# A change to a kernel

A Trainium2 kernel in raw Bass. Each change is traced through the code before it is run; then its result is given, and at the end why.

## The inputs

From the reference program:

~~~python
D_MODEL = 1024
BATCH = 1
SEQ = 256
DEPTH = 1
CHUNK = 64
N_META = 16
Q_BLOCK = 128
N_PAD = Q_BLOCK - N_META
PREFIX = N_PAD + N_META
MIX_WIDTH = D_MODEL
RET_HEADS = 4
RET_DV = (MIX_WIDTH // 2) // RET_HEADS
RET_DK = RET_DV // 2
FOX_HEADS = 8
FOX_DH = (MIX_WIDTH // 2) // FOX_HEADS
D_FF = 2816
CONV_W = 3
ROPE_BASE = 10000.0
EPS = 1e-6
NEG = -1e30
RET_QK = RET_HEADS * RET_DK
RET_V = RET_HEADS * RET_DV
FOX_W = FOX_HEADS * FOX_DH
SPLIT_POINTS = (RET_QK, 2 * RET_QK, 2 * RET_QK + RET_V, 2 * RET_QK + 2 * RET_V,
                2 * RET_QK + 2 * RET_V + FOX_W, 2 * RET_QK + 2 * RET_V + 2 * FOX_W,
                2 * RET_QK + 2 * RET_V + 3 * FOX_W)
IN_WIDTH = 2 * RET_QK + 2 * RET_V + 3 * FOX_W + FOX_HEADS
DEPTH_2 = 2
SB_HEADS = 8
SB_HEAD_DIM = 64
SB_WIDTH = SB_HEADS * SB_HEAD_DIM
CONV_CH = D_MODEL // 2
CONV_K = 31
NORM_EPS = 1e-6
LN_EPS = 1e-5
IN_SIZES = [SB_WIDTH, SB_WIDTH, SB_WIDTH, CONV_CH, CONV_CH, D_MODEL, D_MODEL]
def setup_inputs(seed=0):
    out = dict(first_inputs(seed))
    for name, value in second_inputs(seed + 1).items():
        if name != "x":
            out[name + "_2"] = value
    return out
def setup_inputs(seed=0):
    import zlib
    import numpy as np
    out = dict(_drawn_inputs(seed))
    spreads = {}
    factors = {'ret_norm_g': 5.411,
     'ffn_norm_g': 3.419,
     'conv_b': 5.02,
     'conv_b_2': 3.576,
     'conv_ln_b_2': 6.626}
    for name, (base, spread) in spreads.items():
        noise = np.random.default_rng([zlib.crc32(name.encode()), seed]).standard_normal(out[name].shape)
        drawn = base * np.exp(spread * noise) if base else spread * noise
        out[name] = __import__('jax').numpy.asarray(drawn.astype(out[name].dtype))
    for name, factor in factors.items():
        out[name] = (out[name] * factor).astype(out[name].dtype)
    return out
~~~

## The kernel

This version passes the check below. Parts that the changes do not touch are left out, as marked.

~~~python
from collections import namedtuple
from contextlib import ExitStack
import numpy as np
import concourse.bass as bass
from concourse import mybir
F32 = mybir.dt.float32
F32R = mybir.dt.float32r
ALU = mybir.AluOpType
ACT = mybir.ActivationFunctionType
P = 128
D = 1024
DC = D // P
SEQ, META = 256, 16
T = META + SEQ
FF = 2816
FC = FF // P
LAYERS = 2
RET_H, RET_DK, RET_DV, CHUNK = 4, 64, 128, 64
FOX_H, FOX_DH = 8, 64
SB_H, SB_DH = 8, 64
CONV_W, CONV_K = 3, 31
CC = 4
T_A, T_B = META - CONV_W + 1, META
HALF_D = D // 2
G_FIRST_LAST = 3 + 3 * LAYERS
LAST_SLABS, LAST_HALF = FC, FC // 2
# ... lines 27 to 57 left out
BLK = [(0, 128), (128, 256), (256, 272)]
SB_AT = [16, 288, 0]
SBW, SB_SEG = 432, 144
FOX_A, FOX_B, FOX_W = slice(0, P), slice(P, 3 * P), 3 * P
FOX_MASK = FOX_W + T
FOX_LO = slice(32, 32 + FOX_H)
RET_FROM = [0, 80, 208]
RET_AT = [0, 272, 464]
RETW = 528
# ... lines 67 to 76 left out
PRM_G = 0
PRM_RETG = 80
PRM_WFF = PRM_RETG + RET_H
PRM_CW1 = PRM_WFF + DC * FOX_H
PRM_CB1 = PRM_CW1 + FC * CONV_W
PRM_CW2 = PRM_CB1 + FC
PRM_CB2 = PRM_CW2 + LAYERS * CC * CONV_K
PRM_LNG = PRM_CB2 + LAYERS * CC
PRM_LNB = PRM_LNG + LAYERS * CC
# ... lines 86 to 94 stand in the diff
SC1["ff"] = (SC1["decay"][0], T)
SC1["fe"] = (SC1["decay"][0] + T, T)
SC1["fm"] = (SC1["decay"][0] + 2 * T, T)
SC1_CONST = SC1["prob"][0]
# ... lines 99 to 143 left out
FORGET, TURN_V = 2, 5
FOX_AT = [6, 8, 10, 12, 14]
FOX_PAIRS, TAIL = 4, 4
# ... lines 147 to 152 stand in the diff
def build(nc, hT, meta2, w8, w11, fbias, prm_d, cst1_d, cst_d, gain_d, out_d):
    ctx = ExitStack()
    with ctx:
        def sb(name, shape, dt=F32):
            return ctx.enter_context(nc.sbuf_tensor(name, shape, dt))
        def sem(name):
            return ctx.enter_context(nc.semaphore(name))
# ... lines 160 to 169 left out
        proj = sb("proj", [P, 24, T])
# ... lines 171 to 183 left out
        rinv = sb("rinv", [P, T])
        gmix = sb("gmix", [P, 2 * DC])
        ones = cst[:, 0:P]
        ident = cst[:, P:2 * P]
        signs = proj[:, RG:RG + 4, :].rearrange("p c t -> p (c t)")[:, 0:2 * P + SBW]
        minus_later, minus_ones, hide = signs[:, 0:P], signs[:, P:2 * P], signs[:, 2 * P:]
        def s1(name):
            a, n = SC1[name]
            return scr[:, a:a + n]
# ... lines 193 to 199 stand in the diff
        prob, probT, decay_a = (s1(x).rearrange("p (b n) -> p b n", b=2) for x in ("prob", "probT", "decay"))
        prob_tail = s1("prob")[:, 0:T]
        qz = s1("qz").rearrange("p (c n) -> p c n", c=CC)
        decay_b = proj[:, RET_DECAY:RET_DECAY + 4, :].rearrange("p c t -> p (c t)")[:, 0:2 * RETW].rearrange("p (b n) -> p b n", b=2)
        decays = [decay_a, decay_b]
        vT2 = [s1("prob")[:, 0:3 * P], s1("prob")[:, 3 * P:], s1("qz")[:, 0:3 * P], s1("lf")]
# ... lines 206 to 213 stand in the diff
        keep, attn = (s2(x).rearrange("p (b n) -> p b n", b=2) for x in ("keep", "attn"))
        keep_hi, keep_lo = (ax[:, k, SPARE_KEEP:SPARE_KEEP + 4, :].rearrange("p c t -> p (c t)")[:, 0:2 * SBW]
                            .rearrange("p (b n) -> p b n", b=2) for k in range(2))
# ... lines 217 to 220 left out
        flat = proj[:, :, :].rearrange("p c t -> p (c t)")
# ... lines 222 to 227 left out
        W = [ctx.enter_context(nc.psum_tensor(f"W{i}", [P, 512], F32)) for i in range(4)]
        XP = ctx.enter_context(nc.psum_tensor("XP", [P, 2, 512], F32))
        XQ = ctx.enter_context(nc.psum_tensor("XQ", [P, 2, 512], F32))
        X = [XP[:, 0, :], XP[:, 1, :], XQ[:, 0, :], XQ[:, 1, :]]
        fox_out = XQ[:, :, FOX_W:]
        tail_out = XQ[:, 1, FOX_W:].rearrange("p (c h q) -> p c h q", c=CC, h=2)
        raw_landed = [sem(f"raw_landed{j}") for j in range(4)]
        hi_ready = [sem(f"hi_ready{j}") for j in range(4)]
        lo_ready = [sem(f"lo_ready{j}") for j in range(4)]
        mm_done = sem("mm_done")
        evac_done = sem("evac_done")
        xh_ready, xl_ready = sem("xh_ready"), sem("xl_ready")
        sq_ready, acc_done = sem("sq_ready"), sem("acc_done")
        acc_zero = sem("acc_zero")
        stat_mm, sqrt_ready, r_ready = (sem(x) for x in ("stat_mm", "sqrt_ready", "r_ready"))
        conv_ready, act_ready = sem("conv_ready"), sem("act_ready")
        prod_ready = sem("prod_ready")
        ah_ready, al_ready = sem("ah_ready"), sem("al_ready")
        cv_first, cv_step = sem("cv_first"), sem("cv_step")
        zero_set, warm_set, rest_zero = sem("zero_set"), sem("warm_set"), sem("rest_zero")
        half_landed = sem("half_landed")
        hi_first, lo_first = sem("hi_first"), sem("lo_first")
        h_landed = [sem(f"h_landed{i}") for i in range(DC // 2)]
# ... lines 251 to 264 stand in the diff
                             "rsqrt_ready", "rn_step", "rg_ready", "ro_ready", "ro_hi", "ro_lo"))
        gain_step, gain_ready = sem("gain_step"), sem("gain_ready")
        fin_zero, fin_sq, fin_add, fin_mm, fin_sqrt, fin_ready, fin_h = (
            sem(x) for x in ("fin_zero", "fin_sq", "fin_add", "fin_mm", "fin_sqrt", "fin_ready", "fin_h"))
        meta_sq, meta_sum, meta_h, meta_hi, meta_lo = (
            sem(x) for x in ("meta_sq", "meta_sum", "meta_h", "meta_hi", "meta_lo"))
        wo_half, minus_ready = sem("wo_half"), sem("minus_ready")
        ln_high, ln_low = sem("ln_high"), sem("ln_low")
        sum_hi, sum_lo = sem("sum_hi"), sem("sum_lo")
        glu_sig, u_ready, conv_step = (sem(x) for x in ("glu_sig", "u_ready", "conv_step"))
        v2_mm, v2_ready = sem("v2_mm"), sem("v2_ready")
        z_mm, soft_step, keep_ready, cum_mm, attn_ready, o_mm, o_hi, o_lo, hide_ready, tap_first, keep_high, keep_low = (
            sem(x) for x in ("z_mm", "soft_step", "keep_ready", "cum_mm", "attn_ready", "o_mm", "o_hi", "o_lo",
                             "hide_ready", "tap_first", "keep_high", "keep_low"))
        ln_step, ln_sum, ln_mm, ln_cent, ln_sq, ln_sqrt, ln_rcp, ln_norm, ln_silu, s_hi, s_lo = (
            sem(x) for x in ("ln_step", "ln_sum", "ln_mm", "ln_cent", "ln_sq", "ln_sqrt", "ln_rcp", "ln_norm",
                             "ln_silu", "s_hi", "s_lo"))
        sig_ready, mix_ready, mix_hi, mix_lo = (
            sem(x) for x in ("sig_ready", "mix_ready", "mix_hi", "mix_lo"))
        h_turned, h_moved = sem("h_turned"), sem("h_moved")
        tok_mm, tok_res, tok_sq, pre_ready, tok_gain, tok_root, tok_ready, out_vector, out_scalar, out_sent = (
            sem(x) for x in ("tok_mm", "tok_res", "tok_sq", "pre_ready", "tok_gain", "tok_root", "tok_ready", "out_vector",
# ... lines 287 to 289 left out
            return DC * p
        def first_square(m):
            return (X[0], X[1], W[3])[m % 3][:, 0:T]
# ... lines 293 to 299 stand in the diff
            at = (0, 0, 3 * P, T)[hd]
            return X[hd][0:T - 2 * P, at:at + 64]
        POOL_ALL, SHARED, POOL_NONE = (0, 1, 2, 3), (0, 2), ()
# ... lines 303 to 308 left out
        UP1, WO1, DOWN1 = x_places(T_A, T_B), a_places(T_A), (d_places(T_B), SHARED)
# ... lines 310 to 404 left out
        def _(pool):
            def lo(g, j, place):
                pool.wait_ge(hi_ready[j], g + 1)
                pool.tensor_tensor(low(j, place), packed(j, place), high(j, place).bitcast(F32),
                                   ALU.subtract).then_inc(lo_ready[j], 1)
# ... lines 410 to 416 left out
                    lo(g, j, UP[0][j])
            def slab_lo(s):
# ... lines 419 to 424 stand in the diff
            pool.wait_ge(gate_step, 1)
            pool.tensor_tensor(wffr[:, 1, :], wff, wffr[:, 0, :].bitcast(F32), ALU.subtract).then_inc(gate_step, 1)
            for s in range(2, 6):
                slab_lo(s)
            pool.wait_ge(ff_step, 2)
            slab_lo(6)
            pool.wait_ge(cst_landed, 32)
            pool.tensor_copy(identr[:, :], ident).then_inc(hide_ready, 1)
            pool.tensor_copy(hider[:, :], hide).then_inc(hide_ready, 1)
            pool.tensor_copy(later_r[:, :], minus_later).then_inc(hide_ready, 1)
            pool.tensor_copy(selr[:, :], ident[0:P, 0:FOX_H]).then_inc(gate_step, 1)
            pool.wait_ge(gate_step, 3)
            pool.tensor_copy(selr[FOX_LO, :], ident[FOX_LO, FOX_LO]).then_inc(gate_step, 1)
            pool.wait_ge(gate_step, 4)
            pool.tensor_copy(tailr[:, :].rearrange("p (h q) -> p h q", h=FOX_H),
                             selr[:, :].bitcast(F32).rearrange("p (h q) -> p h q", q=1).to_broadcast(
                                 [P, FOX_H, T - 2 * P])).then_inc(mask_ready, 1)
            pool.memset(qz[:, :, :], 0.0).then_inc(qz_zero, 1)
            pool.memset(proj[:, FQ:FK + 2 * CC - 1, 0:T_A], 0.0).then_inc(q_zero, 1)
# ... lines 444 to 476 left out
        def _(act):
# ... lines 478 to 485 left out
            def sqrt_stat(p, t=0, fin=False):
                act.wait_ge(stat_mm, p + 1)
                act.activation(rinv[:, t:], X[3][:, t:T], ACT.Sqrt, scale=-1.0 / D if p > 1 else 1.0 / D,
                               bias=eps[:, 1:2] if fin else eps[:, 0:1]).then_inc(sqrt_ready, 1)
# ... lines 490 to 494 left out
            def split_x(p, m, t=0):
                act.activation(xh[:, bass.ds(m, 1), t:], h[:, bass.ds(m, 1), t:], ACT.Copy,
                               scale=prm[:, bass.ds(PRM_G + 8 * p + m, 1)]).then_inc(xh_ready, 1)
            def square(p, m, b, t=0):
                act.activation(sq[:, b, t:], h[:, bass.ds(m, 1), t:], ACT.Square).then_inc(sq_ready, 1)
            def ffn_up(g, f, p, own, nxt, conv=False, t=0, fin=False):
                ta = T_A if conv else t
                def group(i, own, nxt, first=False):
                    for j in range(4):
# ... lines 504 to 508 left out
                        if j % 2 == 0 and conv:
                            act.wait_ge(evac_done, 4 * (g + i) + j + 1)
                            act.activation(actv[:, b, t:], gate[:, b, t:T], ACT.Identity,
                                           scale=prm[:, bass.ds(PRM_CW1 + CONV_W * c, 1)],
                                           bias=prm[:, bass.ds(PRM_CB1 + c, 1)]).then_inc(cv_first, 1)
# ... lines 514 to 528 left out
                if fin:
                    act.wait_ge(fin_mm, 1)
                    act.activation(fin_r[:, T_B:], X[2][:, T_B:T], ACT.Sqrt, scale=1.0 / D,
                                   bias=eps[:, 0:1]).then_inc(fin_sqrt, 1)
# ... lines 533 to 542 left out
            def two_norms_tail(p, m, b, n):
                act.wait_ge(acc_done, DC * p + m - 1)
                act.wait_ge(evac_done, n)
                act.activation(sq[:, b, T_B:], h[:, bass.ds(m, 1), T_B:], ACT.Square,
                               scale=gmix[:, bass.ds(DC + m, 1)]).then_inc(sq_ready, 1)
# ... lines 548 to 550 left out
                act.activation(xh[:, bass.ds(m, 1), T_B:], h[:, bass.ds(m, 1), T_B:], ACT.Copy,
                               scale=gmix[:, bass.ds(m, 1)]).then_inc(xh_ready, 1)
            def meta_split(p):
                act.wait_ge(mm_done, 4 * G_DN1)
                act.wait_ge(m2_landed, 16)
                for m in range(DC):
                    act.activation(xh[:, m, 0:META], m2[:, m, :], ACT.Copy,
                                   scale=prm[:, PRM_G + DC * p + m:PRM_G + DC * p + m + 1]).then_inc(meta_hi, 1)
# ... lines 559 to 626 left out
            act.wait_ge(mm_done, 1)
# ... lines 628 to 633 left out
            def values_on_tokens(b, bank):
                act.wait_ge(vt_mm, b + 1)
                act.wait_ge(rest_zero, 1)
                r = BLK[b][1] - BLK[b][0]
                act.activation(vT[0:r, b, :], X[bank][0:r, :], ACT.Copy).then_inc(vt_ready, 1)
            def tail_query(c):
                act.wait_ge(evac_done, FQ + 2 * c + 1)
                act.wait_ge(qz_zero, 1)
                for half in range(2):
                    p0, q0, w = 64 * half, 2 * (T - 2 * P) * c + (T - 2 * P) * half, T - 2 * P
# ... lines 644 to 658 stand in the diff
                    act.activation(probT[:, 0, :], X[2][:, 0:FOX_W], ACT.Copy).then_inc(ft_ready, 1)
                else:
                    act.activation(probT, XQ[:, :, 0:FOX_W], ACT.Copy).then_inc(ft_ready, 1)
            def fox_hi(i):
                act.wait_ge(fo_mm, i + 1)
                if i == TAIL:
                    for half in range(2):
                        p0 = 64 * half
                        act.activation(ah[p0:p0 + 64, CC:DC, 2 * P:T], tail_out[p0:p0 + 64, :, half, :],
                                       ACT.Copy).then_inc(fo_hi, 1)
                else:
                    act.activation(ah[:, CC + i, 0:2 * P].rearrange("p (b n) -> p b n", b=2), fox_out,
                                   ACT.Copy).then_inc(fo_hi, 1)
            def ret_decay(hd):
# ... lines 673 to 679 stand in the diff
                act.wait_ge(rt_mm, hd + 1)
                if hd == 0:
                    act.wait_ge(rs_ready, 3)
                act.activation(vT2[hd], X[2][:, 0:3 * P], ACT.Copy).then_inc(rt_ready, 1)
            def ret_square(hd):
                act.wait_ge(ro_mm, hd + 1)
                act.activation(proj[:, RET_O + hd, :], X[3][:, 0:T], ACT.Copy).then_inc(ro_copy, 1)
                act.activation(proj[:, RET_SQ + hd, :], X[3][:, 0:T], ACT.Square).then_inc(ro_sq, 1)
            def ret_sqrt(hd):
                act.wait_ge(rv_mm, hd + 1)
                act.activation(X[hd % 2][:, 0:T], X[hd % 2][:, 0:T], ACT.Sqrt, scale=1.0 / RET_DV,
                               bias=eps[:, 0:1]).then_inc(rsqrt_ready, 1)
# ... lines 692 to 751 left out
            def mixer(g, l, p, t):
                def first_tap(c):
                    act.wait_ge(u_ready, CC * l + c + 1)
                    act.activation(y[:, c, t:], u[:, c, t:T], ACT.Identity,
                                   scale=prm[:, PRM_CW2 + CC * CONV_K * l + CONV_K * c:PRM_CW2 + CC * CONV_K * l + CONV_K * c + 1],
                                   bias=prm[:, PRM_CB2 + CC * l + c:PRM_CB2 + CC * l + c + 1]).then_inc(tap_first, 1)
# ... lines 758 to 838 left out
                for c in range(CC):
                    act.wait_ge(ln_norm, CC * l + c + 1)
                    act.activation(y[:, c, t:], y[:, c, t:], ACT.Silu, scale=prm[:, PRM_LNG + CC * l + c:PRM_LNG + CC * l + c + 1],
                                   bias=prm[:, PRM_LNB + CC * l + c:PRM_LNB + CC * l + c + 1]).then_inc(ln_silu, 1)
# ... lines 843 to 872 left out
            def token_root(b):
# ... lines 874 to 876 left out
                act.activation(tok_rec[:, b:b + 1], tok_sum[:, k:k + 1], ACT.Sqrt, scale=1.0 / D,
                               bias=tok_pre[:, 2 * b:2 * b + 1]).then_inc(tok_root, 1)
            def token_scale(b):
                act.wait_ge(tok_ready, b + 1)
                act.wait_ge(tok_gain, b + 1)
                act.activation(scaled_t[:, b, 0:CC, :], htok[:, 0:CC, b, :], ACT.Copy,
                               scale=tok_rec[:, b:b + 1]).then_inc(out_scalar, 1)
# ... lines 884 to 902 left out
        def _(dve):
# ... lines 904 to 915 left out
            def scaled(out, bank, n, t=0):
                dve.wait_ge(mm_done, n)
                return dve.tensor_tensor(out, W[bank][:, t:T], rinv[:, t:], ALU.mult)
# ... lines 919 to 1020 left out
            def gains():
                last, first = (prm[:, PRM_G + DC * k:PRM_G + DC * k + DC] for k in (G_FIRST_LAST, 2))
# ... lines 1023 to 1071 left out
            def first_out_proj(g, p, t):
                def add(m):
# ... lines 1074 to 1113 left out
            def lo_part(j, half):
# ... lines 1115 to 1119 left out
                dve.tensor_tensor(low(j, place, a, e), packed(j, place, a, e), high(j, place, a, e).bitcast(F32),
                                  ALU.subtract).then_inc(lo_ready[j] if half else lo_first, 1)
            dve.wait_ge(prm_landed, 16)
            dve.tensor_tensor(wffg[:, :, :], wff_s[:, :, :],
                              prm[:, PRM_G:PRM_G + DC].rearrange("p (k n) -> p k n", n=1).to_broadcast([P, DC, FOX_H]),
                              ALU.mult).then_inc(wffg_ready, 1)
# ... lines 1126 to 1131 left out
                dve.wait_ge(h_landed[m // 2], 16)
                take_lo(0, m)
            lo_part(1, 0)
            lo_part(1, 1)
            for m in range(DC):
                add_square(0, m, m % 2, first=m == 0)
            def rows(b):
                return BLK[b][1] - BLK[b][0]
            def forget_gates():
                dve.wait_ge(ff_mm, 1)
                dve.tensor_tensor(ff_s, X[2][0:FOX_H, 0:T], rinv[0:FOX_H, :], ALU.mult).then_inc(ff_step, 1)
                dve.wait_ge(ff_step, 1)
                dve.wait_ge(fb_landed, 16)
                dve.tensor_scalar(fm_s, ff_s, fb_s, 0.0, ALU.add, ALU.min).then_inc(ff_step, 1)
# ... lines 1146 to 1183 stand in the diff
                dve.wait_ge(fp_step, i + 1)
                if i == TAIL:
                    dve.tensor_scalar(prob_tail, X[0][:, 0:T], rsinv[:, 0, 0:1], None, ALU.mult).then_inc(fp_ready, 1)
                    return
                for b, cols in enumerate((FOX_A, FOX_B)):
                    w = P * (b + 1)
                    dve.tensor_tensor(prob[:, :, cols], XP[:, :, cols], rsinv[:, :, b:b + 1].to_broadcast([P, 2, w]),
                                      ALU.mult).then_inc(fp_ready, 1)
            def fox_lo(i):
                if i == TAIL:
                    for half in range(2):
                        p0 = 64 * half
                        dve.wait_ge(fo_hi, FOX_PAIRS + half + 1)
                        dve.tensor_tensor(al[p0:p0 + 64, CC:DC, 2 * P:T], tail_out[p0:p0 + 64, :, half, :],
                                          ah[p0:p0 + 64, CC:DC, 2 * P:T].bitcast(F32), ALU.subtract).then_inc(fo_lo, 1)
                    return
                dve.wait_ge(fo_hi, i + 1)
                dve.tensor_tensor(al[:, CC + i, 0:2 * P].rearrange("p (b n) -> p b n", b=2), fox_out,
                                  ah[:, CC + i, 0:2 * P].bitcast(F32).rearrange("p (b n) -> p b n", b=2),
                                  ALU.subtract).then_inc(fo_lo, 1)
# ... lines 1204 to 1207 left out
            def rotary(k, s, dst):
                t = first_token(s)
                a, part = W[s % 4][:, t:T], proj[:, s, t:]
# ... lines 1211 to 1215 left out
                if s % 2:
# ... lines 1217 to 1220 left out
                    dve.tensor_tensor(proj[:, dst + 1, t:], a, proj[:, s - 1, t:], ALU.add).then_inc(evac_done, 2)
# ... lines 1222 to 1227 left out
            def ret_last_weights():
                dve.wait_ge(rs_mm, 2)
                for hd in (2, 0, 1, 3):
                    d = decays[hd // 2][0:T - 2 * P, hd % 2, RET_AT[2]:RETW]
                    dve.scalar_tensor_tensor(d, ret_last(hd), RET_DK ** -0.5, d, ALU.mult, ALU.mult).then_inc(rs_ready, 1)
            def ret_norm(hd):
# ... lines 1234 to 1236 left out
                dve.scalar_tensor_tensor(proj[:, RET_O + hd, :], proj[:, RET_O + hd, :], prm[:, PRM_RETG + hd:PRM_RETG + hd + 1],
                                         X[hd % 2][:, 0:T], ALU.mult, ALU.mult).then_inc(rn_step, 1)
            for s in range(4 * N_QKV1):
# ... lines 1240 to 1250 stand in the diff
                    fox_lo(FOX_AT.index(s - 4))
                if s == RET_V + RET_H - 1:
                    fox_lo(TAIL)
# ... lines 1254 to 1262 left out
                if RQ <= s < RV:
                    rotary((s - RQ) // 2, s, ROTQ if s < RK else ROTK)
                else:
                    if s == FQ:
                        dve.wait_ge(q_zero, 1)
# ... lines 1268 to 1274 stand in the diff
                    forget_logs()
            ret_norm(RET_H - 1)
            def ret_gate(hd):
                dve.wait_ge(rn_step, 2 * hd + 2)
                dve.wait_ge(rg_ready, hd + 1)
                dve.tensor_tensor(proj[:, RET_O + hd, T_A:], proj[:, RET_O + hd, T_A:], ret_silu(hd),
                                  ALU.mult).then_inc(ro_ready, 1)
            def ret_lo(hd):
                dve.wait_ge(ro_hi, hd + 1)
                dve.tensor_tensor(al[:, hd, :], proj[:, RET_O + hd, :], ah[:, hd, :].bitcast(F32),
                                  ALU.subtract).then_inc(ro_lo, 1)
# ... lines 1286 to 1435 left out
            def token_residual(b, first, n):
                bank = X[0] if first % CC else W[2 * b + first // CC]
                part = bank[:, 0:P * n].rearrange("p (m n) -> p m n", n=P)
# ... lines 1439 to 1482 left out
        def _(pe):
# ... lines 1484 to 1486 left out
            def slab(g, j, rhs, out, at=0, start=True, stop=True, each=None):
                places, low_first, pairs = rhs
                pe.wait_ge(lo_ready[j], g + 1)
                for k, (mh, ml) in enumerate(pairs):
# ... lines 1491 to 1493 left out
                    first, last = start and k == 0, stop and k == len(pairs) - 1
# ... lines 1495 to 1566 left out
            def last_down(g, f):
                def products(n, b, half, a=0, e=HALF_D):
                    out = X[0][:, 0:e - a] if a else W[2 * b + half][:, 0:e]
                    for k in range(2):
# ... lines 1571 to 1573 left out
                        first, last = n % LAST_HALF == 0 and k == 0, n % LAST_HALF == LAST_HALF - 1 and k == 1
# ... lines 1575 to 1616 left out
            def mm(out, lhsT, rhs, start):
                return pe.matmul(out, lhsT, rhs, start=start, stop=True, skip_group_check=True)
# ... lines 1619 to 1630 left out
            def first_slab():
# ... lines 1632 to 1650 left out
                ins.then_inc(mm_done, 1)
                gates.then_inc(ff_mm, 1)
            def second_slab():
                for half in range(2):
# ... lines 1655 to 1658 left out
                    for k in range(half * DC // 2, (half + 1) * DC // 2):
                        wh, wl = weights(1, first_x(1)[1], k)
                        pe.matmul(W[1][:, 0:T], wh, xh[:, k, :], start=k == 0, stop=False, skip_group_check=True)
# ... lines 1662 to 1683 stand in the diff
                    pe.wait_ge(fp_ready, 2 * c)
                pe.wait_ge(evac_done, FK + 2 * c + 1)
                q, k = proj[:, FQ + 2 * c, :], proj[:, FK + 2 * c, :]
                for half in range(2):
                    sel = selr[:, 2 * c + half:2 * c + half + 1].to_broadcast([P, P])
                    own = X[half][:, 0:FOX_W].rearrange("p (s n) -> p s n", n=P)[:, 0:3:2, :]
                    masks = fmaskr[:, 0:FOX_W].rearrange("p (s n) -> p s n", n=P)[:, 0:3:2, :]
                    mm(own, identr[:, :], masks, True)
                    mm(X[half][:, 0:FOX_W], sel, csums, False)
                for b, cols in enumerate((FOX_A, FOX_B)):
                    for half in range(2):
                        p = slice(64 * half, 64 * half + 64)
                        ins = mm(X[half][:, cols], q[p, P * b:P * b + P], k[p, 0:P * (b + 1)], False)
                ins.then_inc(fl_mm, 1)
# ... lines 1698 to 1704 stand in the diff
                for c in range(CC):
                    rows = slice(32 * c, 32 * c + 32)
                    ins = mm(out[rows, :], qz[:, c, rows], proj[:, FK + 2 * c, :], False)
                ins.then_inc(fl_mm, 1)
            def fox_turn(i):
                if i:
                    pe.wait_ge(fo_lo, i)
                pe.wait_ge(fp_ready, 2 * i + 2)
                for half in range(2):
                    for k in range(3):
                        ins = pe.transpose(X[2 + half][:, P * k:P * k + P], prob[:, half, P * k:P * k + P], ident)
                ins.then_inc(ft_mm, 1)
            def tail_turn():
                pe.wait_ge(fo_lo, FOX_PAIRS)
                pe.wait_ge(fp_ready, 2 * FOX_PAIRS + 1)
                for b, (a, e) in enumerate(BLK):
                    ins = pe.transpose(X[2][0:e - a, P * b:P * b + P], prob_tail[:, a:e], ident)
                ins.then_inc(ft_mm, 1)
            def fox_values(c):
# ... lines 1724 to 1732 left out
                ins.then_inc(fo_mm, 1)
            def tail_values(c):
# ... lines 1735 to 1738 left out
                for b in range(3):
                    for half in range(2):
                        p0, q0, q1 = 64 * half, w * c + w // 2 * half, w * c + w // 2 * (half + 1)
                        ins = mm(X[3][p0:p0 + 64, FOX_W + q0:FOX_W + q1], vT[:, b, P * c + p0:P * c + p0 + 64],
                                 probT[:, 0, P * b + q0:P * b + q1], b == 0)
                if c == CC - 1:
# ... lines 1745 to 1750 stand in the diff
                    ins.then_inc(vt_mm, 1)
            def ret_turn(hd):
                pe.wait_ge(evac_done, RV + hd + 1)
# ... lines 1754 to 1758 left out
                for b, (a, e) in enumerate(BLK):
                    ins = pe.transpose(X[2][0:e - a, P * b:P * b + P], proj[:, RV + hd, a:e], ident)
# ... lines 1761 to 1780 left out
            def ret_values(hd):
# ... lines 1782 to 1785 left out
                if hd == RET_H - 1:
                    pe.wait_ge(fo_lo, FOX_PAIRS + 2)
# ... lines 1788 to 1791 left out
            def ret_sums(hd):
# ... lines 1793 to 1795 left out
                mm(X[hd % 2][:, 0:T], ones, proj[:, RET_SQ + hd, :], True).then_inc(rv_mm, 1)
            pe.wait_ge(warm_set, 1)
            keep_warm(WARM_UP)
            for s in range(4 * N_QKV1):
# ... lines 1800 to 1802 left out
                    second_slab()
                else:
                    project(s // 4, s % 4, x_rhs(first_token(s)), t=first_token(s))
# ... lines 1806 to 1815 stand in the diff
                if s == FOX_AT[TAIL]:
                    tail_logits()
                if s - 2 in FOX_AT[:FOX_PAIRS]:
# ... lines 1819 to 1821 left out
                if s - 3 in FOX_AT[:FOX_PAIRS]:
# ... lines 1823 to 1851 left out
            def mixer(g, l, t):
# ... lines 1853 to 1869 left out
                def sums(c):
# ... lines 1871 to 1881 left out
                    for bank in range(2):
                        both = X[bank][:, mid:SBW].rearrange("p (s n) -> p s n", n=SB_SEG)[:, :, P:SB_SEG]
# ... lines 1884 to 1961 left out
def down_slabs(w):
    rows = w.reshape(FC, P, D)
# ... lines 1964 to 1967 left out
def branch_slabs(w):
    cols = chunk_cols(0, DC)
    return [np.concatenate([tiles(w, cols[2 * j]), tiles(w, cols[2 * j + 1])], 1) for j in range(4)]
def chunked(v):
    return np.asarray(v).reshape(-1, P).T
def constants():
    i = np.arange(P)
    ident = np.eye(P)
    later_than = (i[:, None] >= i[None, :])
    unseen = np.ones((P, SBW))
    for b, (a, e) in enumerate(BLK):
# ... lines 1979 to 1985 stand in the diff
    dist = np.full((P, RETW), 1e5)
    for b, (a, e) in enumerate(BLK):
        s, t = a + i[:, None], np.arange(RET_FROM[b], T)[None, :]
        seen = ((s + PAD) // CHUNK <= (t + PAD) // CHUNK) & (s < T)
        dist[:, RET_AT[b]:RET_AT[b] + T - RET_FROM[b]] = np.where(seen, np.abs(t - s), 1e5)
    half = RET_DK // 2
# ... lines 1992 to 1998 stand in the diff
    from concourse.bass_utils import run_bass_kernel_spmd
    a = {k: np.asarray(v) for k, v in inputs.items()}
    w_in = a["w_in"][0]
    at = np.cumsum([0, 256, 256, 512, 512, 512, 512, 512])
    order = chunk_cols(at[6], CC) + interleaved(chunk_cols(at[4], CC), chunk_cols(at[5], CC)) + half_heads(at[0]) + half_heads(at[1]) + chunk_cols(at[2], 8)
    s8 = [tiles(w_in, c) for c in order]
    w_out = np.roll(a["w_out"][0], D // 2, axis=0)
    cols = chunk_cols(0, DC)
    for rows in (w_out[:D // 2], w_out[D // 2:]):
        s8 += [np.concatenate([tiles(rows, cols[2 * j]), tiles(rows, cols[2 * j + 1])], 1) for j in range(2)]
# ... lines 2009 to 2011 left out
    for l in range(LAYERS):
        for f in ("ffn1", "ffn2"):
            up = [tiles(w, c) for c in chunk_cols(0, FC) for w in (a[f + "_w_gate_2"][l], a[f + "_w_up_2"][l])]
            if f == "ffn2":
                w = a["w_in_2"][l]
                cols = (interleaved(chunk_cols(1536, 4), chunk_cols(2048, 4)) + chunk_cols(1024, 4)
# ... lines 2018 to 2036 left out
    first, every = constants()
    arrays = {
# ... lines 2039 to 2046 left out
        "gain": np.tile(a["final_norm_2"].reshape(1, DC, P), (P, 1, 1)),
# ... lines 2048 to 2057 left out
~~~

## The check

Each version is built for the chip and then run in the instruction-level simulator with its race detector on. The run must end, and the outputs must be finite and agree with the reference within bounds. A version can fail by a data race, a semaphore race, a deadlock, NaN or inf, wrong values, a read of memory that it has not written, or a refusal by the build. The simulator fills memory that was never written with NaN and refuses most reads of bytes that still belong to an earlier tile. The race detector takes semaphore waits and drains, with what follows from them, as order. Queue order serves between TensorE's matmuls and transposes, except in the row-tile case below; on another engine it does not order a compute instruction's write after an earlier compute instruction's read, whatever the distance. It also counts as data races, when nothing orders them, two engines on one PSUM bank and 32-partition quadrant, reads included; two matmuls from different row tiles of one tiling mode into one bank and quadrant; and two Pool instructions in which different Q7 cores both read or both write the same 16 partitions, the cores being counted from each operand's start partition. A wait on an engine's compute instruction covers its earlier compute instructions. Most reads of SBUF or PSUM bytes last written under another tensor's name are refused, padding included.

## Change 1, to the kernel above

~~~diff
--- before.py
+++ after.py
@@ -86,9 +86,9 @@
 PRM_N = PRM_LNB + LAYERS * CC
 o = 0
 SC1 = {}
-for name, n in [("later", T), ("mask", FOX_MASK), ("dist", RETW), ("cos", T), ("sin", T), ("prob", 2 * FOX_W),
+for name, n in [("mask", FOX_MASK), ("dist", RETW), ("cos", T), ("sin", T), ("prob", 2 * FOX_W),
                 ("probT", 2 * FOX_W), ("decay", 2 * RETW), ("qz", CC * P), ("wffg", DC * FOX_H),
-                ("fbias", 1), ("lf", 3 * P), ("mx", 6), ("nmx", 4), ("rsum", 4), ("rinv", 4)]:
+                ("fbias", 1), ("lf", 3 * P), ("nmx", 4), ("rsum", 4), ("rinv", 4)]:
     SC1[name] = (o, n)
     o += n
 SC1_N = o
@@ -147,6 +147,7 @@
 RET_S, RET_T, RET_V, RET_SUM = 17, 18, 19, 20
 WARM_UP = 3
 FV, FQ, FK, RQ, RK, RV, RG = 0, 4, 5, 12, 14, 16, 20
+FOX_QUERIES = range(FQ, FK + 2 * CC - 1, 2)
 ROTQ, ROTK, RET_O, RET_DECAY, RET_SQ = 0, 2, 12, 4, 8
 SPARE_SUM, SPARE_MASK, SPARE_KEEP = 8, 9, 16
 VV, QQ, GSB, GCV = 0, 4, 8, 16
@@ -193,7 +194,7 @@
         def s2(name):
             a, n = SC2[name]
             return scr[:, a:a + n]
-        later, fmask, dist, cos, sin = (s1(x) for x in ("later", "mask", "dist", "cos", "sin"))
+        fmask, dist, cos, sin = (s1(x) for x in ("mask", "dist", "cos", "sin"))
         spare = ax[:, 0, SPARE_MASK:SPARE_MASK + 4, :].rearrange("p c t -> p (c t)")
         fmaskr, csums = spare[:, 0:FOX_MASK], spare[:, FOX_MASK:FOX_MASK + FOX_W]
         csumr = ah[0:P, SPARE_SUM, :]
@@ -206,8 +207,7 @@
         wffg = s1("wffg").rearrange("p (k n) -> p k n", k=DC)
         wff_s = prm[:, PRM_WFF:PRM_WFF + DC * FOX_H].rearrange("p (k n) -> p k n", k=DC)
         ff_s, fe_s, fm_s, fb_s = (s1(x)[0:FOX_H, :] for x in ("ff", "fe", "fm", "fbias"))
-        lf_s = s1("lf").rearrange("p (b r n) -> p b r n", b=3, r=P // FOX_H)
-        mx, nmx, rsum, rsinv = (s1(x).rearrange("p (b n) -> p b n", b=2) for x in ("mx", "nmx", "rsum", "rinv"))
+        nmx, rsum, rsinv = (s1(x).rearrange("p (b n) -> p b n", b=2) for x in ("nmx", "rsum", "rinv"))
         kpad = s2("kpad").rearrange("p (c n) -> p c n", c=CC)
         u = s2("u").rearrange("p (c n) -> p c n", c=CC)
         y = s2("y").rearrange("p (c n) -> p c n", c=CC)
@@ -251,14 +251,14 @@
         prm_landed, late_landed, cst_landed, c1_landed, m2_landed = (
             sem(x) for x in ("prm_landed", "late_landed", "cst_landed", "c1_landed", "m2_landed"))
         fb_landed, q_zero, eps_set = sem("fb_landed"), sem("q_zero"), sem("eps_set")
-        wffg_ready, ff_mm, ff_step, ff_log, lt_mm, lf_ready, c_mm, c_ready = (
-            sem(x) for x in ("wffg_ready", "ff_mm", "ff_step", "ff_log", "lt_mm", "lf_ready", "c_mm", "c_ready"))
+        wffg_ready, ff_mm, ff_step, ff_log, csum_zero, c_ready = (
+            sem(x) for x in ("wffg_ready", "ff_mm", "ff_step", "ff_log", "csum_zero", "c_ready"))
         vt_mm, vt_ready, rt_mm, rt_ready = (sem(x) for x in ("vt_mm", "vt_ready", "rt_mm", "rt_ready"))
         mask_ready, gate_step, qz_zero, qz_ready, lf_zero = (
             sem(x) for x in ("mask_ready", "gate_step", "qz_zero", "qz_ready", "lf_zero"))
-        fl_mm, fl_max, fl_exp, fp_step, fp_ready, ft_mm, ft_ready, fo_mm, fo_hi, fo_lo, fl_step = (
+        fl_mm, fl_max, fl_exp, fp_step, fp_ready, ft_mm, ft_ready, fo_mm, fo_hi, fo_lo = (
             sem(x) for x in ("fl_mm", "fl_max", "fl_exp", "fp_step", "fp_ready", "ft_mm", "ft_ready", "fo_mm",
-                             "fo_hi", "fo_lo", "fl_step"))
+                             "fo_hi", "fo_lo"))
         rot_scale, rot_step, rot_ready = sem("rot_scale"), sem("rot_step"), sem("rot_ready")
         rs_mm, rd_ready, rs_ready, ro_mm, ro_copy, ro_sq, rv_mm, rsqrt_ready, rn_step, rg_ready, ro_ready, ro_hi, ro_lo = (
             sem(x) for x in ("rs_mm", "rd_ready", "rs_ready", "ro_mm", "ro_copy", "ro_sq", "rv_mm",
@@ -293,7 +293,7 @@
         def gated(b, conv, t):
             return prod[:, b, t:] if conv else W[2 * b + 1][:, t:T]
         def first_token(s):
-            return T_A if s in range(FQ, FK + 2 * CC - 1, 2) or RQ <= s < RK or s >= RG else 0
+            return T_A if s in FOX_QUERIES or RQ <= s < RK or s >= RG else 0
         def ret_silu(hd):
             return (XQ[:, 0, T_A:T], XQ[:, 1, T_A:T], XP[:, 0, T_A:T], XP[:, 1, T_A:T])[hd]
         def ret_last(hd):
@@ -419,6 +419,8 @@
                 lo(s // 4, s % 4, first_x(s)[s % 4])
             for k, value in enumerate((EPS, EPS * EPS, LN_EPS)):
                 pool.memset(eps[:, k:k + 1], value).then_inc(eps_set, 1)
+            pool.memset(csums.bitcast(F32), 0.0).then_inc(csum_zero, 1)
+            pool.memset(csumr.bitcast(F32), 0.0).then_inc(csum_zero, 1)
             wff = prm[:, PRM_WFF:PRM_WFF + DC * FOX_H]
             pool.wait_ge(prm_landed, 16)
             pool.tensor_copy(wffr[:, 0, :], wff).then_inc(gate_step, 1)
@@ -644,15 +646,16 @@
                     act.activation(qz[p0:p0 + 64, c, q0:q0 + w], proj[p0:p0 + 64, FQ + 2 * c, 2 * P:T],
                                    ACT.Copy).then_inc(qz_ready, 1)
             def fox_exp(i):
-                act.wait_ge(fl_max, i + 1)
                 if i == TAIL:
-                    act.activation(X[0][:, 0:T], X[0][:, 0:T], ACT.Exp, bias=nmx[:, 0, 0:1], scale=FOX_DH ** -0.5,
+                    act.wait_ge(fl_max, 2 * FOX_PAIRS + 1)
+                    act.activation(X[0][:, 0:T], X[0][:, 0:T], ACT.Exp, bias=nmx[:, 0, 0:1],
                                    accum_out=rsum[:, 0, 0:1]).then_inc(fl_exp, 1)
                     return
-                for half in range(2):
-                    for b, cols in enumerate((FOX_A, FOX_B)):
+                for b, cols in enumerate((FOX_A, FOX_B)):
+                    act.wait_ge(fl_max, 2 * i + b + 1)
+                    for half in range(2):
                         act.activation(XP[:, half, cols], XP[:, half, cols], ACT.Exp, bias=nmx[:, half, b:b + 1],
-                                       scale=FOX_DH ** -0.5, accum_out=rsum[:, half, b:b + 1]).then_inc(fl_exp, 1)
+                                       accum_out=rsum[:, half, b:b + 1]).then_inc(fl_exp, 1)
             def fox_probT(i):
                 act.wait_ge(ft_mm, i + 1)
                 if i == TAIL:
@@ -673,7 +676,7 @@
                 if hd == 0:
                     act.wait_ge(c1_landed, 16)
                 elif hd == 2:
-                    act.wait_ge(fl_max, FOX_PAIRS + 1)
+                    act.wait_ge(fl_max, 2 * FOX_PAIRS + 1)
                 act.activation(decays[hd // 2][:, hd % 2, :], dist, ACT.Exp,
                                scale=float(np.log1p(-2.0 ** (-5.0 - hd)))).then_inc(rd_ready, 1)
             def ret_vT(hd):
@@ -1146,38 +1149,31 @@
             def forget_logs():
                 dve.wait_ge(ff_log, 3)
                 dve.wait_ge(ff_step, 2)
-                dve.tensor_tensor(ff_s, fm_s, X[3][0:FOX_H, 0:T], ALU.subtract).then_inc(ff_step, 1)
-            def forget_tokens():
-                dve.wait_ge(lt_mm, 1)
+                dve.tensor_tensor(X[3][0:FOX_H, 0:T], fm_s, X[3][0:FOX_H, 0:T], ALU.subtract).then_inc(ff_step, 1)
+                dve.wait_ge(ff_step, 3)
                 dve.wait_ge(lf_zero, 1)
-                for b in range(3):
-                    both = X[2][0:rows(b), FOX_H * b:FOX_H * b + FOX_H].rearrange("p (r n) -> p r n", r=1)
-                    dve.tensor_scalar(lf_s[0:rows(b), b, 0:5:4, :], both.to_broadcast([rows(b), 2, FOX_H]),
-                                      -1.0 / FOX_DH ** -0.5, None, ALU.mult).then_inc(lf_ready, 1)
+                dve.tensor_tensor_scan(X[2][0:FOX_H, 0:T], X[3][0:FOX_H, 0:T], s1("lf")[0:FOX_H, 0:T], 0.0, ALU.subtract,
+                                       ALU.add).then_inc(ff_step, 1)
             def forget_parts():
-                dve.wait_ge(c_mm, 1)
-                for b, cols in enumerate((FOX_A, FOX_B)):
-                    dve.tensor_copy(csums[:, cols], X[2][0:P, 0:P * (b + 1)]).then_inc(c_ready, 1)
-                dve.wait_ge(c_ready, 2)
-                for b, cols in enumerate((FOX_A, FOX_B)):
-                    dve.tensor_tensor(csums[FOX_LO, cols], X[2][FOX_LO, 0:P * (b + 1)], csums[FOX_LO, cols].bitcast(F32),
+                dve.wait_ge(ff_step, 4)
+                dve.wait_ge(csum_zero, 2)
+                parts = (csums[:, FOX_A], csums[:, FOX_B], csumr)
+                widths = (P, 2 * P, T)
+                for part, w in zip(parts, widths):
+                    dve.tensor_copy(part[0:FOX_H, :], X[2][0:FOX_H, 0:w]).then_inc(c_ready, 1)
+                dve.wait_ge(c_ready, 3)
+                for part, w in zip(parts, widths):
+                    dve.tensor_tensor(part[FOX_LO, :], X[2][0:FOX_H, 0:w], part[0:FOX_H, :].bitcast(F32),
                                       ALU.subtract).then_inc(c_ready, 1)
-                dve.tensor_copy(csumr, X[2][0:P, 0:T]).then_inc(c_ready, 1)
-                dve.wait_ge(c_ready, 5)
-                dve.tensor_tensor(csumr[FOX_LO, :], X[2][FOX_LO, 0:T], csumr[FOX_LO, :].bitcast(F32),
-                                  ALU.subtract).then_inc(c_ready, 1)
             def fox_max(i):
                 dve.wait_ge(fl_mm, i + 1)
                 if i == TAIL:
-                    dve.tensor_reduce(mx[:, 0, 0:1], X[0][:, 0:T], mybir.AxisListType.X, ALU.max).then_inc(fl_step, 1)
-                    dve.wait_ge(fl_step, 2 * i + 1)
-                    dve.tensor_scalar(nmx[:, 0, 0:1], mx[:, 0, 0:1], -FOX_DH ** -0.5, None, ALU.mult).then_inc(fl_max, 1)
+                    dve.tensor_reduce(nmx[:, 0, 0:1], X[0][:, 0:T], mybir.AxisListType.X, ALU.max,
+                                      negate=True).then_inc(fl_max, 1)
                     return
                 for b, cols in enumerate((FOX_A, FOX_B)):
-                    dve.tensor_reduce(mx[:, :, b:b + 1], XP[:, :, cols].rearrange("p h (k n) -> p h k n", k=1),
-                                      mybir.AxisListType.X, ALU.max).then_inc(fl_step, 1)
-                dve.wait_ge(fl_step, 2 * i + 2)
-                dve.tensor_scalar(nmx, mx[:, :, 0:2], -FOX_DH ** -0.5, None, ALU.mult).then_inc(fl_max, 1)
+                    dve.tensor_reduce(nmx[:, :, b:b + 1], XP[:, :, cols].rearrange("p h (k n) -> p h k n", k=1),
+                                      mybir.AxisListType.X, ALU.max, negate=True).then_inc(fl_max, 1)
             def fox_probs(i):
                 dve.wait_ge(fl_exp, 4 * i + (1 if i == TAIL else 4))
                 dve.reciprocal(rsinv, rsum).then_inc(fp_step, 1)
@@ -1240,11 +1236,10 @@
                 if s == 0:
                     norm_factor(0)
                     dve.wait_ge(r_ready, 1)
+                if s == TURN_V - 1:
+                    forget_parts()
                 if s == TURN_V:
-                    forget_tokens()
                     rotary_scales()
-                if s == TURN_V + 1:
-                    forget_parts()
                 if s - 2 in FOX_AT:
                     fox_probs(FOX_AT.index(s - 2))
                 if s - 4 in FOX_AT[:FOX_PAIRS]:
@@ -1268,7 +1263,12 @@
                     if s == RG:
                         dve.wait_ge(minus_ready, 1)
                     t = first_token(s)
-                    scaled(proj[:, s, t:], s % 4, s + 1, t).then_inc(evac_done, 1)
+                    if s in FOX_QUERIES:
+                        dve.wait_ge(mm_done, s + 1)
+                        dve.scalar_tensor_tensor(proj[:, s, t:], W[s % 4][:, t:T], FOX_DH ** -0.5, rinv[:, t:], ALU.mult,
+                                                 ALU.mult).then_inc(evac_done, 1)
+                    else:
+                        scaled(proj[:, s, t:], s % 4, s + 1, t).then_inc(evac_done, 1)
                 if s == 2:
                     forget_gates()
                 if s == 3:
@@ -1662,22 +1662,10 @@
                         pe.matmul(W[1][:, 0:T], wh, xl[:, k, :], start=False, stop=False, skip_group_check=True)
                         ins = pe.matmul(W[1][:, 0:T], wl, xh[:, k, :], start=False, stop=k == DC - 1, skip_group_check=True)
                 ins.then_inc(mm_done, 1)
-            def forget_turn():
-                pe.wait_ge(ff_step, 3)
-                for b, (a, e) in enumerate(BLK):
-                    ins = mm(X[2][0:e - a, FOX_H * b:FOX_H * b + FOX_H], ff_s[:, a:e], ident[0:FOX_H, 0:FOX_H], b == 0)
-                ins.then_inc(lt_mm, 1)
-            def forget_sums():
-                pe.wait_ge(lf_ready, 3)
-                pe.wait_ge(c1_landed, 16)
-                for b, (a, e) in enumerate(BLK):
-                    ins = mm(X[2][0:P, a:T], lf_s[:, b, :, :].rearrange("p r n -> p (r n)"),
-                             later[:, 0:T - a], b == 0)
-                ins.then_inc(c_mm, 1)
             def fox_logits(c):
                 if c == 0:
                     pe.wait_ge(vt_ready, 3)
-                    pe.wait_ge(c_ready, 4)
+                    pe.wait_ge(c_ready, 6)
                     pe.wait_ge(hide_ready, 3)
                     pe.wait_ge(mask_ready, 2)
                 else:
@@ -1698,7 +1686,6 @@
             def tail_logits():
                 pe.wait_ge(fp_ready, 2 * FOX_PAIRS)
                 pe.wait_ge(qz_ready, 2 * CC)
-                pe.wait_ge(c_ready, 6)
                 out = X[0][:, 0:T]
                 mm(out, identr[:, :], fmaskr[:, FOX_W:], True)
                 mm(out, tailr[:, :], csumr, False)
@@ -1745,6 +1732,7 @@
                     ins.then_inc(fo_mm, 1)
             def fox_turn_v():
                 pe.wait_ge(evac_done, FV + CC)
+                pe.wait_ge(ff_step, 4)
                 for b, bank in enumerate((0, 1, 3)):
                     for c in range(CC):
                         ins = turn(X[bank], c, proj[:, FV + c, :], b)
@@ -1806,10 +1794,7 @@
                 if s == FORGET:
                     pe.wait_ge(cst_landed, 32)
                     stat(0)
-                if s == TURN_V - 1:
-                    forget_turn()
                 if s == TURN_V:
-                    forget_sums()
                     fox_turn_v()
                 if s in FOX_AT[:FOX_PAIRS]:
                     fox_logits(FOX_AT.index(s))
@@ -1979,7 +1964,6 @@
         key, query = P * b + i[:, None], np.arange(P * b, T)[None, :]
         unseen[:, SB_AT[b]:SB_AT[b] + T - P * b] = ~((key < query) & (key < T))
     every = np.concatenate([np.ones((P, P)), ident, -1.0 * later_than, -np.ones((P, P)), NEG * unseen], 1)
-    later = (i[:, None] <= np.arange(T)[None, :])
     keys, rows = np.arange(T)[None, :], np.concatenate([i, i + P, 2 * P + i % (T - 2 * P)])
     mask = np.concatenate([np.where(keys[:, 0:w] <= rows[P * b:P * b + P, None], 0.0, HIDDEN)
                            for b, w in enumerate((P, 2 * P, T))], 1)
@@ -1992,7 +1976,7 @@
     inv = 1.0 / (np.float32(10000.0) ** (np.arange(half, dtype=np.float32) / np.float32(half)))
     ang = (np.arange(T, dtype=np.float32)[None, :] + np.float32(PAD)) * inv.astype(np.float32)[:, None]
     ang = np.tile(ang, (RET_H, 1)).astype(np.float32)
-    first = np.concatenate([later, mask, dist, np.cos(ang), np.sin(ang)], 1)
+    first = np.concatenate([mask, dist, np.cos(ang), np.sin(ang)], 1)
     return first.astype(np.float32), every.astype(np.float32)
 def kernel(**inputs):
     import concourse.bacc as bacc
~~~

### Trace

1. The hunks in order.
- The SC1 table loses `later` and `mx`, so offsets shift down.
- `FOX_QUERIES = range(4, 12, 2)` is new and holds slabs 4, 6, 8, 10. `first_token` uses it.
- The views `later`, `lf_s` and `mx` go.
- Semaphores `lt_mm`, `lf_ready`, `c_mm` and `fl_step` go, and `csum_zero` comes.
- Pool clears `csums` and `csumr`.
- `fox_exp` loses its scale and waits on `fl_max` per block. `ret_decay(2)` waits for 9.
- `forget_logs` works in X[3] and scans into X[2]. `forget_parts` makes six copies or differences.
- `fox_max` reduces straight into `nmx` with `negate=True`.
- DVE calls `forget_parts` at s = 4, and queries are scaled by 1/8.
- PE loses `forget_turn` and `forget_sums`, waits `c_ready` 6 and `ff_step` 4, and drops the tail wait.
- The constants lose `later`.

2. Constants: `first` is now mask, dist, cos, sin. That is the SC1 order before `prob`, so `SC1_CONST` and the array shrink together. The PE wait on `c1_landed` in `forget_sums` served only `later`. In the old order DVE ran `rotary_scales` before its wait on `c_mm`, so that call never drew its order from the removed wait. Its own lines are left out.

3. Does the forget chain keep its counts? `ff_step` goes 1, 2 in `forget_gates`, 3 at the in-place subtract in X[3], and 4 at the scan. The subtract waits `ff_log` 3, so the last ACT log is complete. The scan waits 3. It reads X[3] (PSUM) and `lf` (SBUF), one PSUM tensor input, and writes X[2][0:8, 0:272] in one bank. The old gates in X[2] were read by the instruction that gave `ff_step` 1, also awaited. On PE, `fox_turn_v` overwrites X[3] only after `ff_step` 4. Those bytes are ordered.

4. Does `lf` hold zeros? `lf_zero` is awaited before the scan; the memset is in left-out lines. The old code wrote only groups 0 and 4 of each 16-group row and used the rest as zeros, which points to a whole clear. The wait now sits after the s = 3 evacuation instead of at s = 5. A cycle would need the clear to depend on evacuation 5; the printed Pool lines show nothing of the kind, and the position of the clear is not visible.

5. Scan arithmetic: `ALU.subtract, ALU.add` with zeros gives the negative running sum if the state is the left operand, and an alternating sum if it is the right one. The printed lines do not settle this, and the Trainium skill does not say. It stays an open risk for values, seen only at the output comparison.

6. `forget_parts`: c_ready reaches 3 by copies to rows 0:8, then 6 by differences to rows 32:40, which read the copies after `wait_ge(c_ready, 3)`. Each difference has one PSUM input and one SBUF input, both at partition 0, and an output at partition 32. `selr` has ones at rows 0..7 and 32..39, so these rows match. The remaining rows come from the two Pool clears, with `csum_zero` 2 awaited before the copies. `csums` is 656 to 1040 of the 1152-element spare, so it fits and does not touch `fmaskr`. PE waits `c_ready` 6 before the first logits, which also covers the tail's `csumr`.

7. Scaling: the old logits q.k minus 8C, times 1/8, equal the new (q/8).k minus C. All query slabs 4, 6, 8, 10 take the 1/8 branch, and `tail_query` copies the scaled rows. The branch waits `mm_done` s+1 itself. It reads one PSUM operand and one SBUF operand. `HIDDEN` is no longer divided by eight, which masks at least as strongly.

8. `fl_max` counts: pair i gives 2i+1 and 2i+2, so after four pairs it is 8, and the tail gives 9. `fox_exp(TAIL)` and `ret_decay(2)` both wait `2 * FOX_PAIRS + 1` = 9. The counts agree. Is `nmx` rewritten while ACT reads it? Pair i+1's reduce waits `fl_mm`, whose PE side waits `fp_ready 2c`. That follows DVE's wait for `fl_exp` 4i+4, so all ACT reads are done.

9. What does a wait for one block at a time permit? For i = 0 DVE runs:
`tensor_reduce(nmx[:, :, 0:1], XP[:, :, FOX_A] ...)`, increment to 1,
`tensor_reduce(nmx[:, :, 1:2], XP[:, :, FOX_B] ...)`, increment to 2.
ACT for b = 0 executes `act.wait_ge(fl_max, 2 * i + b + 1)`, which is 1. It then activates `XP[:, half, cols]` in place on columns 0:128 for half 0 and half 1. XP is `[P, 2, 512]` F32, so each half is exactly one 2 KiB bank. FOX_A is columns 0:128 and FOX_B is 128:384, so both are in the same bank for each half.

10. Is anything between the second reduce and ACT's first exponentials? The second reduce increments only to 2, and ACT needs 1. DVE has no wait on ACT between its two reduces; `fox_probs` waits on `fl_exp` only later. So DVE's read of XP[:, 0 and 1, 128:384] and ACT's read and write of XP[:, half, 0:128] are unordered on all 128 partitions. The columns are disjoint, but the Trainium skill's PSUM page says a collision is judged by bank and quadrant, and that ScalarE against VectorE counts, reads included. The old code had one `fl_max` increment after both reduces, so ACT could not enter the bank until both had ended. The removed `fl_step` wait and the late `nmx` product carried that separation.

11. Do later pairs repeat it? For i = 3, ACT waits 7 while DVE's second reduce gives 8, with the same overlap. The tail has one reduce and one wait at 9, so it is clean. For b = 1, ACT waits 2i+2, which covers both reduces.

12. Weighing: the bank conflict in XP is open on every pair. Timing makes it likely as well, since the second reduce starts straight after the first. The scan's operand order is a value question met only at the end. The Pool clears through `bitcast(F32)` and the scan's form are a small build risk. The forecast is a data race between the FOX_B reduce on DVE and the FOX_A exponential on ACT in one PSUM bank.

Verdict before the run: it fails with a data race (chance of passing: 5 in 100).

### Result

The version failed with a data race.

~~~text
PsumBankConflict: PSUM bank conflict (core 0): Activation READ(XP) and the earlier DVE READ(XP) both use PSUM bank 4, partitions 0-31, and nothing orders them: the earlier instruction is DVE instruction #48 and engine Activation is only synchronized with DVE instructions through #47.
Prior Instruction I-3606 : DVE TensorReduce out=[dt.float32@scr_set+5282:[[5560, 128], [2, 2]]] in=[dt.float32@XP_set+128:[[1024, 128], [512, 2], [1, 256]]] op=AluOpType.max axis=AxisListType.X negate=True  update:S[fl_max]++1
Current Instruction I-1443 : ACT Activation wait:S[fl_max]>=1 out=[dt.float32@XP_set:[[1024, 128], [1, 128]], dt.float32@scr_set+5285:[[5560, 128], [1, 1]]] in=[dt.float32@XP_set:[[1024, 128], [1, 128]], dt.float32@scr_set+5281:[[5560, 128], [1, 1]], 1, 0] func=ActivationFunctionType.Exp  update:S[fl_exp]++1
~~~

## Trying a fix

Steps 9 and 10 found it: DVE #48 is the FOX_B reduce (XP_set+128, nmx at 5282), while ACT, waiting only for `fl_max` 1 and so ordered through #47, reads XP columns 0:128 in bank 4. The repair must make block 0 also wait for the second increment, 2i+2.

~~~diff
--- before.py
+++ after.py
@@ -653,5 +653,5 @@
                     return
                 for b, cols in enumerate((FOX_A, FOX_B)):
-                    act.wait_ge(fl_max, 2 * i + b + 1)
+                    act.wait_ge(fl_max, 2 * i + 2)
                     for half in range(2):
                         act.activation(XP[:, half, cols], XP[:, half, cols], ACT.Exp, bias=nmx[:, half, b:b + 1],
~~~

Both reduces of pair i complete at `fl_max` 2i+2, so no exponential shares an XP bank with one. The counts stay 8 after four pairs and 9 at the tail, and neither reduce waits on an exponential of its own pair, so no cycle arises. The reduced `nmx` and scaled queries are unchanged. The main remaining risk is wrong values from the operand order of the subtracting scan, which the race stopped the check from reaching. Chance of passing: 80 in 100.

The patched version gave wrong values.

~~~text
output 0 (1, 256, 1024): relative error 1.756e-01 (under 2e-2 is asked for); farthest at (0, 79, 142): -0.6319941282272339 for -1.5947000980377197
~~~

### A second try, on top of the first

The race no longer shows, so the first patch held; a fault that it hid now shows. Output 0 is finite but off by 1.756e-01, against 2e-2. The other printed arithmetic agrees: queries carry 1/8, `selr` matches the part rows, and `nmx` is the negated maximum. What remains is the open risk of step 5, and the message does not name it. With x0, x1 the logs in X[3], the bias must be -x0, -x0-x1. If `ALU.subtract` takes data minus state, the scan gives x0, x1-x0: an alternating sum, finite and wrong. That is the likely cause, set off by the change's scan line. The repair must supply a negative running sum under either operand order: negate the logs in the subtract before it, then scan with additions only.

~~~diff
--- before.py
+++ after.py
@@ -1150,8 +1150,8 @@
                 dve.wait_ge(ff_log, 3)
                 dve.wait_ge(ff_step, 2)
-                dve.tensor_tensor(X[3][0:FOX_H, 0:T], fm_s, X[3][0:FOX_H, 0:T], ALU.subtract).then_inc(ff_step, 1)
+                dve.tensor_tensor(X[3][0:FOX_H, 0:T], X[3][0:FOX_H, 0:T], fm_s, ALU.subtract).then_inc(ff_step, 1)
                 dve.wait_ge(ff_step, 3)
                 dve.wait_ge(lf_zero, 1)
-                dve.tensor_tensor_scan(X[2][0:FOX_H, 0:T], X[3][0:FOX_H, 0:T], s1("lf")[0:FOX_H, 0:T], 0.0, ALU.subtract,
+                dve.tensor_tensor_scan(X[2][0:FOX_H, 0:T], X[3][0:FOX_H, 0:T], s1("lf")[0:FOX_H, 0:T], 0.0, ALU.add,
                                        ALU.add).then_inc(ff_step, 1)
             def forget_parts():
~~~

X[3] now holds the negated logs, and adding them to the state and to the zeros in `lf` gives the negative sum whichever operand comes first. Buffers, waits and counts stay as they were, and each instruction still has one PSUM tensor input. If the scan already took state minus data, this patch changes nothing in value and the error lies in a line not suspected here. That is the main risk, and the finite, moderate error makes it the less likely case. Chance of passing: 87 in 100.

The patched version passed the check.

The run confirms that the race repair and the sign repair suffice together. The race repair alone was run in the first try and gave wrong values; the sign repair alone was not run, and the patched version was not run on a chip. The two patches together cure both faults. It gives up the overlap of the first block's exponentials with the second reduce. The sign could also be mended in `forget_parts`: scan the logs with additions and negate the sum while splitting it.

## Why change 1 failed

The check states the deciding rule, and the PSUM page of the Trainium skill bears it out: two engines on one bank and quadrant collide, reads included, whatever the columns. Before the change, one `fl_max` increment followed both reduces, behind the `fl_step` wait, and so kept ACT out of the bank.

A chip would be harmed if the two overlap in time: that page measures ScalarE against VectorE in one bank and quadrant, disjoint columns included, as `PSUM_COLLISION`, with wrong data for colliding readers. That kernel was not run on a chip.

The second fault was one of value. A scan whose first operation is `ALU.subtract` depends on which side the state stands, while an addition does not. The runs bear out data minus state. Before the change, the sums were matmuls of the logs with the `later` matrix and the sign came from a plain multiplication, so no such order entered.

The trace in hindsight. The forecast of a data race was right. Steps 9 and 10 decided it. Step 11's values 7 and 8 for pair 3, and 9 for the tail, recount correctly. The message settles only the bank conflict of pair 0; the check stopped before the later pairs could show it.

Step 5 left the scan's operand order open, and that doubt proved to be a second fault: with the race cured and the scan unchanged the values were wrong, and with the logs negated and the scan adding they passed. Step 12 weighed it only as a value question. Step 7 is false where it takes the new logits to be (q/8).k minus C: that needs the scan to give the negative running sum, and with data minus state the changed code added an alternating sum instead. The pass also bears out step 4, on the clearing of `lf`, which rested on left-out lines and an inference from the old access pattern, and the build risks that step 12 named did not come about.

To carry over. When one semaphore wait after several PSUM accesses is split into a wait per column block, check whether the blocks share a bank and a 32-partition quadrant: another engine let in after the first block can collide with the access to the next, though the columns are disjoint. When a scan subtracts, settle which operand is the state, or negate the data first and add.
